# A change to a kernel

A Trainium2 kernel in Tile for eight cores. Each change is traced through the code before it is run; then its result is given, and at the end why.

## The inputs

From the reference program:

~~~python
D_MODEL = 1024
BATCH = 1
SEQ = 1024
DEPTH = 1
CHUNK = 64
MIX_WIDTH = D_MODEL
POOL_WIDTH = MIX_WIDTH // 2
POOL_WINDOWS = (2, 4, 8, 16)
POOL_GROUPS = len(POOL_WINDOWS)
POOL_GROUP_DIM = POOL_WIDTH // POOL_GROUPS
HGRN_WIDTH = MIX_WIDTH - POOL_WIDTH
HGRN_EXPAND = 128
HGRN_HEADS = HGRN_WIDTH // HGRN_EXPAND
HGRN_DK = HGRN_EXPAND
HGRN_DV = HGRN_WIDTH // HGRN_HEADS
IN_COLS = POOL_WIDTH + 4 * HGRN_WIDTH
D_FF = 2816
CONV_WIDTH = 3
LN_EPS = 1e-5
RMS_EPS = 1e-6
ALPHA = (2.0 * DEPTH) ** 0.25
BETA = (8.0 * DEPTH) ** -0.25
kernel_name = "hymba_pool_hgrn2_deepnorm_block"
_first_inputs = setup_float32
_narrow_inputs = setup_float32
~~~

The reference program's inputs, by name, type and shape, before any split over the cores:

~~~text
x: bfloat16 [1, 1024, 1024]
w_in: bfloat16 [1, 1024, 2560]
pool_w: bfloat16 [1, 4, 128, 128]
pool_scale: bfloat16 [1, 512]
hgrn_lb: bfloat16 [2, 512]
hgrn_gnorm: bfloat16 [1, 128]
w_out: bfloat16 [1, 1024, 1024]
ln1_g: bfloat16 [1, 1024]
ln1_b: bfloat16 [1, 1024]
w_up: bfloat16 [1, 1024, 5632]
conv_w: bfloat16 [1, 3, 5632]
conv_b: bfloat16 [1, 5632]
w_down: bfloat16 [1, 2816, 1024]
ln2_g: bfloat16 [1, 1024]
ln2_b: bfloat16 [1, 1024]
~~~

## The kernel

This version passes the check below. Parts that the changes do not touch are left out, as marked.

~~~python
import numpy as np
import ml_dtypes
from concourse import mybir
import concourse.bass as bass
from concourse.kernels.custom_comms.mesh import tile_mesh_allgather_device, tile_mesh_alltoall_device
A = mybir.ActivationFunctionType
O = mybir.AluOpType
BF = mybir.dt.bfloat16
F32 = mybir.dt.float32
U16 = mybir.dt.uint16
ds = bass.ds
G8 = [list(range(8))]
ALPHA = 2.0 ** 0.25
WINDOWS = (2, 4, 8, 16)
NLEV = 5
# ... lines 16 to 18 left out
def _global_consts():
    t = np.arange(128)
    tau = t[:, None]
    tt = t[None, :]
    def span(lo, hi):
        return ((tau > lo) & (tau <= hi)).astype(np.float32)
    r8 = (tt // 8) * 8 + 3
    mats = [np.eye(128, dtype=np.float32), span(r8, tt) - span(tt, r8)]
    masks = [((tau // 8 == tt // 8) & (tau <= tt)).astype(np.float32)]
    for H in (8, 16, 32, 64):
        s0 = (tt // (2 * H)) * 2 * H
        r = s0 + H - 1
        mats.append(np.where(tt > r, span(r, tt), span(tt, r)))
        masks.append(((tau >= s0) & (tau <= r) & (tt > r)).astype(np.float32))
    mats.append((tau <= tt).astype(np.float32))
    mats.append((tau > tt).astype(np.float32))
    return np.concatenate(mats + masks, axis=1).astype(ml_dtypes.bfloat16)
NMAT = 8
def _core_consts():
    out = np.zeros((8, 128, 5 * 128), np.float32)
    t = np.arange(128)
    for c in range(8):
        h, j = c // 2, c % 2
        w = WINDOWS[h]
        tau, tt = t[:, None], t[None, :]
        band = ((tau <= tt) & (tau > tt - w)).astype(np.float32)
        diag = band / w - np.eye(128)
        first = band / np.minimum(tt + 1, w) - np.eye(128)
        cross = ((tau - 128) > tt - w).astype(np.float32) / w
        halo = np.zeros((128, 128), np.float32)
        halo[:16] = cross[112:]
        out[c, :, 0:128] = first if j == 0 else diag
        out[c, :, 128:256] = diag
        out[c, :, 256:384] = cross
        out[c, :, 384:512] = 0.0 if j == 0 else halo
        out[c, :, 512:640] = halo
    return out.astype(ml_dtypes.bfloat16)
def _flags():
    f = np.zeros((8, 128, 2), np.float32)
    for c in range(8):
        f[c, :, 0] = c % 2
    return f
def kernel(tc, ins, outs):
    nc = tc.nc
    V, S, G, T = nc.vector, nc.scalar, nc.gpsimd, nc.tensor
    D = nc.sync
    pid = nc.partition_id()
    h = nc.snap(pid // 2)
    j = nc.snap(pid % 2)
    x, w_in = ins["x"], ins["w_in"]
    gc_d = nc.inline_tensor(_global_consts(), name="gconst")
    cc_d = nc.inline_tensor(_core_consts(), name="cconst")
    fl_d = nc.inline_tensor(_flags(), name="fconst")
    from contextlib import ExitStack
    with ExitStack() as es:
        cp = es.enter_context(tc.sbuf_pool(name="cp", bufs=1))
        wp = es.enter_context(tc.sbuf_pool(name="wp", bufs=2))
        ps = es.enter_context(tc.psum_pool(name="ps", bufs=1))
        xin = [cp.tile([128, 2, 1024], BF, name=f"xin{w}") for w in range(2)]
        xh = [cp.tile([16, 1024], BF, name=f"xh{w}") for w in range(2)]
        gcst = cp.tile([128, (NMAT + NLEV) * 128], BF, name="gcst")
        w_f = cp.tile([128, 8, 128], BF, name="w_f")
        w_qg = cp.tile([128, 8, 256], BF, name="w_qg")
        w_ix = cp.tile([128, 8, 256], BF, name="w_ix")
        lbB = cp.tile([128, 2, 128], BF, name="lbB")
        prm = cp.tile([12, 128], BF, name="prm")
        flg = cp.tile([128, 2], F32, name="flg")
        ccst = cp.tile([128, 5 * 128], BF, name="ccst")
        pw = cp.tile([128, 128], BF, name="pw")
        cw = cp.tile([8, 352], BF, name="cw")
        w_out = cp.tile([128, 8, 512], BF, name="w_outt")
        xres = cp.tile([128, 2, 512], BF, name="xres")
        w_up = cp.tile([128, 2, 8, 352], BF, name="w_upt")
        rowB = cp.tile([128, 4, 512], BF, name="rowB")
        w_dn = cp.tile([128, 8, 3, 512], BF, name="w_dnt")
        wiv = w_in[0].rearrange("(k p) n -> p k n", p=128)
        def load_win(dst, base):
            D.dma_start(out=dst, in_=wiv[:, :, ds(h * 128 + base, 128)])
        def load_x(w):
            off = j * 240 if w == 0 else j * 256 + 496
# ... lines 99 to 119 stand in the diff
        for part in range(2):
            D.dma_start(out=cw[4 * part:4 * part + 3, :], in_=ins["conv_w"][0, :, ds(pid * 352 + 2816 * part, 352)])
            D.dma_start(out=cw[4 * part + 3:4 * part + 4, :], in_=ins["conv_b"][:, ds(pid * 352 + 2816 * part, 352)])
        bulk = []
        def bulk_load(out, in_, lag=2):
            i_ = D.dma_start(out=out, in_=in_)
            if len(bulk) >= lag:
                tc.add_manual_dep(i_.ins, bulk[-lag].ins.name, mybir.DependencyInfo(mybir.DependencyClass.Sync, mybir.DependencyReason.DATA), reason="pace bulk loads")
            bulk.append(i_)
        wov = ins["w_out"][0].rearrange("(k p) n -> p k n", p=128)
        for k in range(0, 8, 4):
            bulk_load(w_out[:, k:k + 4], wov[:, k:k + 4, ds(j * 512, 512)])
        for w in range(2):
# ... lines 133 to 141 stand in the diff
        for r in range(0, 8, 4):
            for m in range(3):
                n = 128 if m < 2 else 96
                bulk_load(w_dn[:n, r:r + 4, m, :], wdv[128 * m:128 * m + n, r:r + 4, ds(j * 512, 512)])
        def mat(k, n=1):
            return gcst[:, k * 128:(k + n) * 128]
        ident = mat(0)
        ones_t = cp.tile([128, 128], BF, name="ones_t")
        V.memset(ones_t[:], 1.0)
        ones_m = ones_t[:]
        def mask(l):
            return gcst[:, (NMAT + l) * 128:(NMAT + l + 1) * 128].bitcast(U16).unsqueeze(1).to_broadcast([128, 2, 128])
# ... lines 154 to 205 stand in the diff
                    T.matmul(pf[:, b], lhsT=xT[:, k, 16 + 128 * b:144 + 128 * b], rhs=w_f[:, k], start=k == 0, stop=k == 7)
            fc = wp.tile([128, 2, 128], F32, name="fc", bufs=1)
            V.tensor_scalar(out=fc[:], in0=pf[:], scalar1=-40.0, scalar2=None, op0=O.max)
            e1 = wp.tile([128, 2, 128], F32, name="e1", bufs=1)
            S.activation(out=e1[:], in_=fc[:], func=A.Exp, scale=-1.0)
            L1 = wp.tile([128, 2, 128], F32, name="L1", bufs=1)
            S.activation(out=L1[:], in_=e1[:], func=A.Ln, bias=1.0)
            le = wp.tile([128, 2, 128], F32, name="le", bufs=1)
            V.tensor_tensor(out=le[:], in0=e1[:], in1=bc2(lbRow), op=O.mult)
            L2 = le
            S.activation(out=L2[:], in_=le[:], func=A.Ln, bias=1.0)
            sn = wp.tile([128, 2, 128], F32, name="sn", bufs=1)
# ... lines 218 to 233 stand in the diff
            S.activation(out=LT[:], in_=eT[:], func=A.Ln, bias=1.0)
# ... lines 235 to 269 stand in the diff
            T.matmul(pn[:, 1], lhsT=mat(7), rhs=lh[:, 1], start=True, stop=True)
            pd1 = ps.tile([128, 2], F32, name="pd1", tag="s1", bufs=4)
            T.matmul(pd1[:, 0:1], lhsT=lh[:, 0], rhs=ones_t[:, 0:1], start=True, stop=False)
            T.matmul(pd1[:, 0:1], lhsT=lh[:, 1], rhs=ones_t[:, 0:1], start=False, stop=True)
            dn = wp.tile([128, 2, 128], F32, name="dn", bufs=1)
# ... lines 275 to 285 stand in the diff
            for b in range(2):
                T.matmul(pS[:], lhsT=kh[:, b], rhs=v[:, b], start=b == 0, stop=b == 1)
# ... lines 288 to 294 stand in the diff
                T.matmul(pe[:, b, :], lhsT=lh[:, b], rhs=mat(1), start=True, stop=True)
            S.activation(out=E[:, 0, 0:256], in_=pe[:].rearrange("p b t -> p (b t)"), func=A.Exp)
            S.activation(out=E[:, 0, 256:512], in_=pe[:].rearrange("p b t -> p (b t)"), func=A.Exp, scale=-1.0)
            for bank in range(1, 4):
                pe = ps.tile([128, 2, 2, 128], F32, name="pe", tag="s1", bufs=4)
                if bank < 3:
                    for b in range(2):
                        T.matmul(pe[:, :, b, :], lhsT=lh[:, b], rhs=mat(2 * bank, 2).rearrange("p (l t) -> p l t", l=2), start=True, stop=True)
                else:
                    for b in range(2):
                        T.matmul(pe[:, 0, b, :], lhsT=lh[:, b], rhs=mat(6), start=True, stop=True)
                    T.matmul(pe[:, 1, 0, :], lhsT=lh[:, 0], rhs=mat(7), start=True, stop=True)
                    T.matmul(pe[:, 1, 1, :], lhsT=lh[:, 1], rhs=mat(6), start=True, stop=False)
                    T.matmul(pe[:, 1, 1, :], lhsT=lh[:, 0], rhs=ones_m, start=False, stop=True)
                S.activation(out=E[:, bank], in_=pe[:].rearrange("p l b t -> p (l b t)"), func=A.Exp)
            x8q = wp.tile([128, 256], BF, name="x8q", bufs=1)
            V.tensor_tensor(out=x8q[:], in0=q2[:], in1=E[:, 0, 0:256], op=O.mult)
            x8k = wp.tile([128, 256], BF, name="x8k", bufs=1)
            V.tensor_tensor(out=x8k[:], in0=kT[:], in1=E[:, 0, 256:512], op=O.mult)
            lev = [(x8k, x8q)]
            for li, H in enumerate((8, 16, 32, 64)):
                X = wp.tile([128, 256], BF, name=f"X{H}", bufs=1)
                Ev = E[:, 1 + li // 2, 256 * (li % 2):256 * (li % 2) + 256].rearrange("p (n s i) -> p n s i", s=2, i=H)
                Xv = X[:].rearrange("p (n s i) -> p n s i", s=2, i=H)
                V.tensor_tensor(out=Xv[:, :, 0], in0=kT[:].rearrange("p (n s i) -> p n s i", s=2, i=H)[:, :, 0], in1=Ev[:, :, 0], op=O.mult)
                V.tensor_tensor(out=Xv[:, :, 1], in0=q2[:].rearrange("p (n s i) -> p n s i", s=2, i=H)[:, :, 1], in1=Ev[:, :, 1], op=O.mult)
                lev.append((X, X))
            qP = wp.tile([128, 256], BF, name="qP", bufs=1)
            V.tensor_tensor(out=qP[:], in0=q2[:], in1=E[:, 3, 0:256], op=O.mult)
            kS = wp.tile([128, 128], BF, name="kS", bufs=1)
# ... lines 325 to 333 stand in the diff
                for b in range(2):
                    T.matmul(pl[:, b], lhsT=a_[:, 128 * b:128 * b + 128], rhs=b_[:, 128 * b:128 * b + 128], start=True, stop=True)
                V.copy_predicated(out=P[:], mask=mask(l), data=pl[:])
            p2 = ps.tile([128, 128], F32, name="p2", tag="s1", bufs=4)
# ... lines 338 to 344 stand in the diff
            T.matmul(pd[:, 1], lhsT=xp[:, 1], rhs=ccst[:, 128:256], start=True, stop=False)
# ... lines 346 to 358 stand in the diff
            sin = wp.tile([128, 128], BF, name="sin")
# ... lines 360 to 369 stand in the diff
                t1 = wp.tile([128, 128], F32, name="t1s", bufs=1)
                V.scalar_tensor_tensor(out=t1[:], in0=ss[:], scalar=dd[:], in1=s0, op0=O.mult, op1=O.add)
                V.scalar_tensor_tensor(out=sin[:], in0=t1[:], scalar=flg[:, 0:1], in1=ss[:], op0=O.mult, op1=O.add)
            po = ps.tile([128, 256], F32, name="po", tag="s1", bufs=4)
            T.matmul(po[:, 0:128], lhsT=v[:, 0], rhs=P[:, 0], start=True, stop=False)
            T.matmul(po[:, 0:128], lhsT=sin[:], rhs=qP[:, 0:128], start=False, stop=True)
            T.matmul(po[:, 128:256], lhsT=v[:, 1], rhs=P[:, 1], start=True, stop=False)
            T.matmul(po[:, 128:256], lhsT=v[:, 0], rhs=P2[:], start=False, stop=False)
            T.matmul(po[:, 128:256], lhsT=sin[:], rhs=qt[:], start=False, stop=True)
            o2 = wp.tile([128, 256], BF, name="o2", bufs=1)
# ... lines 380 to 396 stand in the diff
            sv = wp.tile([128, 2], F32, name=f"sv{nm}")
            V.bn_aggr(out=sv[:], in_=bs[:])
            sr = wp.tile([128, 8, 2], F32, name=f"sr{nm}")
            tile_mesh_allgather_device(tc, sr[:], sv[:], "R p f -> S p R f", replica_groups=G8, stream="n")
            yield
            pr = wp.tile([128, 2, 2], F32, name=f"pr{nm}")
            V.tensor_copy(out=pr[:], in_=sr[:, ds(2 * h, 2), :])
            q = wp.tile([128, 8], F32, name=f"nq{nm}")
            V.tensor_tensor(out=q[:, 0:2], in0=pr[:, 0], in1=pr[:, 1], op=O.add)
            V.tensor_tensor(out=q[:, 2:3], in0=pr[:, 0, 0:1], in1=pr[:, 1, 0:1], op=O.subtract)
            V.tensor_tensor(out=q[:, 3:4], in0=q[:, 2:3], in1=q[:, 2:3], op=O.mult)
            V.scalar_tensor_tensor(out=q[:, 4:5], in0=q[:, 3:4], scalar=0.5, in1=q[:, 1:2], op0=O.mult, op1=O.add)
            V.tensor_scalar(out=q[:, 5:6], in0=q[:, 0:1], scalar1=0.5, scalar2=None, op0=O.mult)
            S.activation(out=q[:, 6:7], in_=q[:, 4:5], func=A.Ln, scale=0.5, bias=eps[:, 1:2])
            S.activation(out=q[:, 7:8], in_=q[:, 6:7], func=A.Exp, scale=-0.5)
            zn = wp.tile([128, 512], BF, name=f"zn{nm}")
            V.tensor_scalar(out=zn[:], in0=z[:], scalar1=q[:, 5:6], scalar2=q[:, 7:8], op0=O.subtract, op1=O.mult)
            res[0] = zn
        def stage2(w, res):
            yrv = res["y", w]
            px = ps.tile([128, 512], F32, name="px", tag="m", bufs=1)
            for a in range(2):
                for hh in range(4):
                    T.matmul(px[:], lhsT=yrv[:, a, 2 * hh:2 * hh + 2, :].rearrange("p r i -> p (r i)"), rhs=w_out[:, 4 * a + hh, :], start=a + hh == 0, stop=a * 4 + hh == 7)
            z = wp.tile([128, 512], F32, name="z", bufs=1)
            V.scalar_tensor_tensor(out=z[:], in0=xres[:, w, :], scalar=ALPHA, in1=px[:], op0=O.mult, op1=O.add)
            r_ = {}
            yield from norm(z, "1", r_)
            zn = r_[0]
            hs = wp.tile([128, 4, 128], BF, name="hs")
            pz = ps.tile([128, 4, 128], BF, name="pz", tag="m", bufs=1)
# ... lines 428 to 434 stand in the diff
            G.tensor_tensor(out=hr[:], in0=zn[:], in1=rowB[:, 0], op=O.mult)
            hr2 = wp.tile([128, 512], F32, name="hr2")
            G.tensor_tensor(out=hr2[:], in0=hr[:], in1=rowB[:, 1], op=O.add)
            res["h", w] = hT
            res["r", w] = hr2
            yield
        tails = {}
        def stage3(w, res):
            hT = res["h", w]
            asend = wp.tile([128, 8, 3, 128], BF, name="asend", bufs=1)
            if True:
                G.memset(asend[96:128, :, 2, :], 0.0)
            accs = {}
            for m in range(3):
                n = 128 if m < 2 else 96
                for part in range(2):
                    pu = ps.tile([128, 512], F32, name="pu", tag="u", bufs=3)
                    for kt in range(8):
                        c_, k = kt // 4, kt % 4
                        rhs = hT[:, :, k, :].rearrange("p (b c) (j i) -> p c j b i", c=2, j=2)[:, c_]
                        T.matmul(pu[:n, :], lhsT=w_up[:, part, kt, 128 * m:128 * m + n], rhs=rhs, start=kt == 0, stop=kt == 7)
                    u = wp.tile([128, 514], BF, name="u", bufs=3)
                    if w == 0:
                        G.memset(u[:n, 0:2], 0.0)
                    else:
                        G.tensor_copy(out=u[:n, 0:2], in_=tails[m, part][:n, :])
                    S.copy(out=u[:n, 2:514], in_=pu[:n, :])
                    if w == 0:
                        tl = cp.tile([128, 2], BF, name=f"tl{m}{part}")
                        G.tensor_copy(out=tl[:n, :], in_=u[:n, 512:514])
                        tails[m, part] = tl
                    m2 = wp.tile([128, 512], BF, name="m2")
                    S.activation(out=m2[:n, :], in_=pu[:n, :], func=A.Identity, scale=cvp(m, part, 2), bias=cvp(m, part, 3))
                    m0 = wp.tile([128, 512], BF, name="m0")
                    (G if part == 1 else V).tensor_scalar(out=m0[:n, :], in0=u[:n, 0:512], scalar1=cvp(m, part, 0), scalar2=None, op0=O.mult)
                    m1 = wp.tile([128, 512], BF, name="m1")
                    V.tensor_scalar(out=m1[:n, :], in0=u[:n, 1:513], scalar1=cvp(m, part, 1), scalar2=None, op0=O.mult)
                    s_ = wp.tile([128, 512], BF, name="s_")
                    V.tensor_tensor(out=s_[:n, :], in0=m2[:n, :], in1=m1[:n, :], op=O.add)
                    ac = wp.tile([128, 512], BF, name=f"ac{part}", bufs=3)
                    V.tensor_tensor(out=ac[:n, :], in0=s_[:n, :], in1=m0[:n, :], op=O.add)
                    accs[m, part] = ac
                    yield
            for m in range(3):
                n = 128 if m < 2 else 96
                ga = wp.tile([128, 512], BF, name="ga")
                S.activation(out=ga[:n, :], in_=accs[m, 0][:n, :], func=A.Gelu_apprx_tanh)
                for jj in range(2):
                    o_ = asend[:n, :, m, 64 * jj:64 * jj + 64].rearrange("p (b c) i -> p b c i", c=2)
                    def dp(t_):
                        return t_[:n, 256 * jj:256 * jj + 256].rearrange("p (b i) -> p b i", b=4).unsqueeze(2).to_broadcast([n, 4, 2, 64])
                    V.tensor_tensor(out=o_, in0=dp(ga), in1=dp(accs[m, 1]), op=O.mult)
                yield
            arv = wp.tile([128, 8, 3, 128], BF, name="arv")
            tile_mesh_alltoall_device(tc, arv[:].rearrange("p r m t -> p r (m t)"), asend[:].rearrange("p r m t -> p r (m t)"), replica_groups=G8, stream="a")
            res["a", w] = arv
            yield
        def stage4(w, res):
            arv, hr2 = res["a", w], res["r", w]
            pz2 = ps.tile([128, 512], F32, name="pz2", tag="m", bufs=1)
            for R in range(8):
                for m in range(3):
                    n = 128 if m < 2 else 96
                    T.matmul(pz2[:], lhsT=arv[:n, R, m, :], rhs=w_dn[:n, R, m, :], start=R + m == 0, stop=R == 7 and m == 2)
            z2 = wp.tile([128, 512], F32, name="z2", bufs=1)
            V.scalar_tensor_tensor(out=z2[:], in0=hr2[:], scalar=ALPHA, in1=pz2[:], op0=O.mult, op1=O.add)
            r_ = {}
            yield from norm(z2, "2", r_)
            zn2 = r_[0]
            o1 = wp.tile([128, 512], BF, name="o1", bufs=1)
            V.tensor_tensor(out=o1[:], in0=zn2[:], in1=rowB[:, 2], op=O.mult)
            ob = wp.tile([128, 512], BF, name="ob")
            V.tensor_tensor(out=ob[:], in0=o1[:], in1=rowB[:, 3], op=O.add)
            oall = wp.tile([128, 8, 512], BF, name="oall", tag="big8")
            tile_mesh_allgather_device(tc, oall[:], ob[:], "R p f -> S p R f", replica_groups=G8, stream="o")
            for jj in range(2):
                dst = outs[0][0, 512 * w + 256 * jj:512 * w + 256 * jj + 256, :].rearrange("(b i) (c n) -> i b c n", b=4, c=2)
                D.dma_start(out=dst, in_=oall[64 * jj:64 * jj + 64].rearrange("p (b c) n -> p b c n", c=2))
            yield
        res = {}
        gens = {}
        stages = {1: stage1, 2: stage2, 3: stage3, 4: stage4}
# ... lines 517 to 536 stand in the diff
            adv(2, 1, 9)
            adv(3, 0, 9)
# ... lines 539 to 543 stand in the diff
~~~

## The check

Each version is built for the chip and then run in the instruction-level simulator with its race detector on. The run must end, and the outputs must be finite and agree with the reference within bounds. A version can fail by a data race, a semaphore race, a deadlock, NaN or inf, wrong values, a read of memory that it has not written, or a refusal by the build. The simulator fills memory that was never written with NaN and refuses most reads of bytes that still belong to an earlier tile. Tile gives a tile its slot at its first write; tiles of one tag take their slots in the order in which the code first writes them, while other ready work may be reordered; a deadlock over slots is found when the kernel is built.

## Change 1, to the kernel above

~~~diff
--- before.py
+++ after.py
@@ -99,21 +99,21 @@
             for b in range(2):
                 D.dma_start(out=xin[w][:, b], in_=x[0, ds(j * 256 + 512 * w + 128 * b, 128), :])
             D.dma_start(out=xh[w][:], in_=x[0, ds(off, 16), :])
+        S.dma_start(out=lbB[:], in_=ins["hgrn_lb"][:, ds(h * 128, 128)].unsqueeze(0).to_broadcast([128, 2, 128]))
         S.dma_start(out=gcst[:, 0:128], in_=gc_d[:, 0:128])
-        S.dma_start(out=lbB[:], in_=ins["hgrn_lb"][:, ds(h * 128, 128)].unsqueeze(0).to_broadcast([128, 2, 128]))
-        S.dma_start(out=prm[0:2, :], in_=ins["hgrn_lb"][:, ds(h * 128, 128)])
-        S.dma_start(out=prm[2:3, :], in_=ins["hgrn_gnorm"][:, :])
-        S.dma_start(out=prm[3:4, :], in_=ins["pool_scale"][:, ds(h * 128, 128)])
-        S.dma_start(out=prm[4:8, :], in_=ins["ln1_g"][0, ds(j * 512, 512)].rearrange("(k p) -> k p", p=128))
-        S.dma_start(out=prm[8:12, :], in_=ins["ln1_b"][0, ds(j * 512, 512)].rearrange("(k p) -> k p", p=128))
-        S.dma_start(out=flg[:], in_=fl_d[ds(pid, 1), :, :].rearrange("o p f -> (o p) f"))
         load_x(0)
         load_win(w_f[:], 1024)
+        D.dma_start(out=prm[0:2, :], in_=ins["hgrn_lb"][:, ds(h * 128, 128)])
+        D.dma_start(out=prm[2:3, :], in_=ins["hgrn_gnorm"][:, :])
+        D.dma_start(out=prm[3:4, :], in_=ins["pool_scale"][:, ds(h * 128, 128)])
+        D.dma_start(out=prm[4:8, :], in_=ins["ln1_g"][0, ds(j * 512, 512)].rearrange("(k p) -> k p", p=128))
+        D.dma_start(out=prm[8:12, :], in_=ins["ln1_b"][0, ds(j * 512, 512)].rearrange("(k p) -> k p", p=128))
+        load_win(w_ix[:, :, 0:128], 1536)
+        D.dma_start(out=gcst[:, 128:], in_=gc_d[:, 128:])
         load_win(w_qg[:, :, 0:128], 512)
-        D.dma_start(out=gcst[:, 128:], in_=gc_d[:, 128:])
-        load_win(w_ix[:, :, 0:128], 1536)
         load_win(w_qg[:, :, 128:256], 2048)
         load_win(w_ix[:, :, 128:256], 0)
+        D.dma_start(out=flg[:], in_=fl_d[ds(pid, 1), :, :].rearrange("o p f -> (o p) f"))
         D.dma_start(out=ccst[:], in_=cc_d[ds(pid, 1), :, :].rearrange("o p f -> (o p) f"))
         D.dma_start(out=pw[:], in_=ins["pool_w"][0, ds(h, 1), :, :].rearrange("o p f -> (o p) f"))
         load_x(1)
@@ -133,9 +133,9 @@
             for jj in range(2):
                 bulk_load(xres[64 * jj:64 * jj + 64, w, :], x[0, ds(h * 64 + 512 * w + 256 * jj, 64), ds(j * 512, 512)])
         wuv = ins["w_up"][0].rearrange("(k p) n -> p k n", p=128)
-        for k in range(0, 8, 4):
+        for k in range(0, 8, 2):
             for part in range(2):
-                bulk_load(w_up[:, part, k:k + 4], wuv[:, k:k + 4, ds(pid * 352 + 2816 * part, 352)])
+                bulk_load(w_up[:, part, k:k + 2], wuv[:, k:k + 2, ds(pid * 352 + 2816 * part, 352)])
         for k, nm in enumerate(("ln1_g", "ln1_b", "ln2_g", "ln2_b")):
             bulk_load(rowB[:, k, :], ins[nm][:, ds(j * 512, 512)].to_broadcast([128, 512]))
         wdv = ins["w_down"][0].rearrange("(r f) n -> f r n", f=352)
@@ -154,52 +154,62 @@
         eps = cp.tile([128, 3], F32, name="eps")
         V.memset(eps[:, 0:1], 1e-6)
         V.memset(eps[:, 1:2], 1e-5)
+        warm = cp.tile([1, 8], F32, name="warm")
         S.preload_act_table_set("natural_log_exp_and_others")
-        pp = ps.tile([128, 64], BF, name="pp", tag="m", bufs=1)
-        T.transpose(pp[:, 0:12], prm[:, :], ident[0:12, 0:12])
-        for m in range(3):
-            n = 128 if m < 2 else 96
-            T.transpose(pp[0:n, 16 + 8 * m:24 + 8 * m], cw[:, 128 * m:128 * m + n], ident[0:8, 0:8])
+        S.activation(out=warm[:, 0:2], in_=eps[0:1, 0:2], func=A.Exp)
+        def dense(n):
+            pw_ = ps.tile([128, 512], F32, name="pwarm", tag="u", bufs=3)
+            for _ in range(n):
+                T.matmul(pw_[:, 0:128], lhsT=ones_m, rhs=ones_m, start=True, stop=True)
+        def bc2(ap):
+            return ap.unsqueeze(1).to_broadcast([128, 2, 128])
+        lr_ = cp.tile([128, 4, 128], F32, name="lrow")
+        lbr = cp.tile([128, 2, 128], F32, name="lbr")
+        lw_ = cp.tile([128, 3, 128], F32, name="lw_")
+        lbRow, omlRow = lbr[:, 0], lbr[:, 1]
         prmT = cp.tile([128, 40], F32, name="prmT")
-        V.memset(prmT[:], 0.0)
-        V.tensor_copy(out=prmT[:, 0:12], in_=pp[:, 0:12])
-        V.tensor_copy(out=prmT[:, 16:32], in_=pp[:, 16:32])
-        V.tensor_copy(out=prmT[0:96, 32:40], in_=pp[0:96, 32:40])
+        lq = cp.tile([128, 6], F32, name="lq")
+        l1mlb = lq[:, 4:5]
+        def lb_rows():
+            V.tensor_tensor(out=lr_[:, 0], in0=lbB[:, 1], in1=lbB[:, 0], op=O.subtract)
+            V.tensor_scalar(out=lr_[:, 1], in0=lr_[:, 0], scalar1=40.0, scalar2=None, op0=O.min)
+            V.tensor_scalar(out=lw_[:, 0], in0=lr_[:, 0], scalar1=-1.0, scalar2=40.0, op0=O.mult, op1=O.min)
+            S.activation(out=lr_[:, 2], in_=lr_[:, 1], func=A.Exp)
+            S.activation(out=lw_[:, 1], in_=lw_[:, 0], func=A.Exp)
+            S.activation(out=lr_[:, 3], in_=lr_[:, 2], func=A.Ln, bias=1.0)
+            S.activation(out=lw_[:, 2], in_=lw_[:, 1], func=A.Ln, bias=1.0)
+            S.activation(out=lbr[:, 0], in_=lr_[:, 3], func=A.Exp, scale=-1.0)
+            S.activation(out=lbr[:, 1], in_=lw_[:, 2], func=A.Exp, scale=-1.0)
+        def params():
+            pp = ps.tile([128, 16], BF, name="pp", tag="m", bufs=1)
+            T.transpose(pp[:, 0:12], prm[:, :], ident[0:12, 0:12])
+            V.tensor_copy(out=prmT[:, 0:12], in_=pp[:, 0:12])
+            V.tensor_tensor(out=lq[:, 0:1], in0=prmT[:, 0:1], in1=prmT[:, 1:2], op=O.subtract)
+            V.tensor_scalar(out=lq[:, 1:2], in0=lq[:, 0:1], scalar1=40.0, scalar2=None, op0=O.min)
+            S.activation(out=lq[:, 2:3], in_=lq[:, 1:2], func=A.Exp)
+            S.activation(out=lq[:, 3:4], in_=lq[:, 2:3], func=A.Ln, bias=1.0)
+            V.tensor_scalar(out=lq[:, 4:5], in0=lq[:, 3:4], scalar1=-1.0, scalar2=None, op0=O.mult)
+        cwT = cp.tile([128, 24], F32, name="cwT")
+        def conv_params():
+            pp = ps.tile([128, 24], BF, name="ppc", tag="m", bufs=1)
+            for m in range(3):
+                n = 128 if m < 2 else 96
+                T.transpose(pp[0:n, 8 * m:8 * m + 8], cw[:, 128 * m:128 * m + n], ident[0:8, 0:8])
+            V.tensor_copy(out=cwT[:, 0:16], in_=pp[:, 0:16])
+            V.tensor_copy(out=cwT[0:96, 16:24], in_=pp[0:96, 16:24])
         def cvp(m, part, k):
             n = 128 if m < 2 else 96
-            return prmT[0:n, 16 + 8 * m + 4 * part + k:16 + 8 * m + 4 * part + k + 1]
-        lq = cp.tile([128, 6], F32, name="lq")
-        V.tensor_tensor(out=lq[:, 0:1], in0=prmT[:, 0:1], in1=prmT[:, 1:2], op=O.subtract)
-        V.tensor_scalar(out=lq[:, 1:2], in0=lq[:, 0:1], scalar1=40.0, scalar2=None, op0=O.min)
-        S.activation(out=lq[:, 2:3], in_=lq[:, 1:2], func=A.Exp)
-        S.activation(out=lq[:, 3:4], in_=lq[:, 2:3], func=A.Ln, bias=1.0)
-        V.tensor_scalar(out=lq[:, 4:5], in0=lq[:, 3:4], scalar1=-1.0, scalar2=None, op0=O.mult)
-        l1mlb = lq[:, 4:5]
-        lr_ = cp.tile([128, 4, 128], F32, name="lrow")
-        lbr = cp.tile([128, 2, 128], F32, name="lbr")
-        V.tensor_tensor(out=lr_[:, 0], in0=lbB[:, 1], in1=lbB[:, 0], op=O.subtract)
-        V.tensor_scalar(out=lr_[:, 1], in0=lr_[:, 0], scalar1=40.0, scalar2=None, op0=O.min)
-        S.activation(out=lr_[:, 2], in_=lr_[:, 1], func=A.Exp)
-        S.activation(out=lr_[:, 3], in_=lr_[:, 2], func=A.Ln, bias=1.0)
-        S.activation(out=lbr[:, 0], in_=lr_[:, 3], func=A.Exp, scale=-1.0)
-        lw_ = cp.tile([128, 3, 128], F32, name="lw_")
-        V.tensor_scalar(out=lw_[:, 0], in0=lr_[:, 0], scalar1=-1.0, scalar2=40.0, op0=O.mult, op1=O.min)
-        S.activation(out=lw_[:, 1], in_=lw_[:, 0], func=A.Exp)
-        S.activation(out=lw_[:, 2], in_=lw_[:, 1], func=A.Ln, bias=1.0)
-        S.activation(out=lbr[:, 1], in_=lw_[:, 2], func=A.Exp, scale=-1.0)
-        lbRow, omlRow = lbr[:, 0], lbr[:, 1]
-        def bc2(ap):
-            return ap.unsqueeze(1).to_broadcast([128, 2, 128])
+            return cwT[0:n, 8 * m + 4 * part + k:8 * m + 4 * part + k + 1]
         st_state = {}
         def stage1(w, res):
             xT = wp.tile([128, 8, 272], BF, name="xT")
-            pts = []
             for b in range(2):
                 pt = ps.tile([128, 8, 128], BF, name="pt", tag="s1", bufs=4)
                 for k in range(8):
                     T.transpose(pt[:, k, :], xin[w][:, b, 128 * k:128 * k + 128], ident)
                 V.tensor_copy(out=xT[:, 0:4, 16 + 128 * b:144 + 128 * b], in_=pt[:, 0:4])
                 S.copy(out=xT[:, 4:8, 16 + 128 * b:144 + 128 * b], in_=pt[:, 4:8])
+            yield "xT"
             pf = ps.tile([128, 2, 128], F32, name="pf", tag="s1", bufs=4)
             for b in range(2):
                 for k in range(8):
@@ -218,16 +228,14 @@
             G.tensor_tensor(out=sn[:], in0=fc[:], in1=L1[:], op=O.add)
             lh = wp.tile([128, 2, 128], BF, name="lh", bufs=1)
             V.tensor_tensor(out=lh[:], in0=L2[:], in1=L1[:], op=O.subtract)
-            yield
+            yield "f"
             pfT = ps.tile([128, 256], F32, name="pfT", tag="s1", bufs=4)
             for k in range(8):
                 T.matmul(pfT[:], lhsT=w_f[:, k], rhs=xT[:, k, 16:272], start=k == 0, stop=k == 7)
+            if w == 0:
+                params()
             fcT = wp.tile([128, 256], F32, name="fcT", bufs=1)
             V.tensor_scalar(out=fcT[:], in0=pfT[:], scalar1=-40.0, scalar2=None, op0=O.max)
-            pqg = ps.tile([128, 2, 256], F32, name="pqg", tag="s1", bufs=4)
-            for z in range(2):
-                for k in range(8):
-                    T.matmul(pqg[:, z], lhsT=w_qg[:, k, 128 * z:128 * z + 128], rhs=xT[:, k, 16:272], start=k == 0, stop=k == 7)
             eT = wp.tile([128, 256], F32, name="eT", bufs=1)
             S.activation(out=eT[:], in_=fcT[:], func=A.Exp, scale=-1.0)
             LT = eT
@@ -235,35 +243,14 @@
             sT = wp.tile([128, 256], F32, name="sT", bufs=1)
             G.tensor_tensor(out=sT[:], in0=fcT[:], in1=LT[:], op=O.add)
             kT = wp.tile([128, 256], BF, name="kT", bufs=1)
+            pi = ps.tile([128, 256], F32, name="pi", tag="s1", bufs=4)
+            for b in range(2):
+                for k in range(8):
+                    T.matmul(pi[:, 128 * b:128 * b + 128], lhsT=xT[:, k, 16 + 128 * b:144 + 128 * b], rhs=w_ix[:, k, 0:128], start=k == 0, stop=k == 7)
+            v = wp.tile([128, 2, 128], BF, name="v", bufs=1)
+            S.copy(out=v[:].rearrange("p b t -> p (b t)"), in_=pi[:])
             S.activation(out=kT[:], in_=sT[:], func=A.Exp, scale=-1.0, bias=l1mlb)
-            qc = wp.tile([128, 512], F32, name="qc", bufs=1)
-            V.tensor_scalar(out=qc[:], in0=pqg[:].rearrange("p z t -> p (z t)"), scalar1=-40.0, scalar2=None, op0=O.max)
-            S.activation(out=qc[:], in_=qc[:], func=A.Exp, scale=-1.0)
-            S.activation(out=qc[:], in_=qc[:], func=A.Ln, bias=1.0)
-            S.activation(out=qc[:], in_=qc[:], func=A.Exp, scale=-1.0)
-            qs = qc[:].rearrange("p (z t) -> p z t", z=2)
-            q2 = wp.tile([128, 256], BF, name="q2", bufs=1)
-            V.tensor_tensor(out=q2[:], in0=pqg[:, 0], in1=qs[:, 0], op=O.mult)
-            gate = wp.tile([128, 256], BF, name="gate")
-            V.scalar_tensor_tensor(out=gate[:], in0=pqg[:, 1], scalar=prmT[:, 2:3], in1=qs[:, 1], op0=O.mult, op1=O.mult)
-            yield
-            pth = ps.tile([128, 8, 16], BF, name="pth", tag="s1", bufs=4)
-            for k in range(8):
-                T.transpose(pth[:, k, :], xh[w][:, 128 * k:128 * k + 128], ident[0:16, 0:16])
-            V.tensor_copy(out=xT[:, :, 0:16], in_=pth[:])
-            pix = ps.tile([128, 2, 256], F32, name="pix", tag="s1", bufs=4)
-            for z in range(2):
-                for b in range(2):
-                    for k in range(8):
-                        T.matmul(pix[:, z, 128 * b:128 * b + 128], lhsT=xT[:, k, 16 + 128 * b:144 + 128 * b], rhs=w_ix[:, k, 128 * z:128 * z + 128], start=k == 0, stop=k == 7)
-            vx = wp.tile([128, 4, 128], BF, name="vx", bufs=1)
-            V.tensor_copy(out=vx[:].rearrange("p a b -> p (a b)"), in_=pix[:].rearrange("p a b -> p (a b)"))
-            v, xp = vx[:, 0:2], vx[:, 2:4]
-            pxh = ps.tile([16, 128], F32, name="pxh", tag="s1", bufs=4)
-            for k in range(8):
-                T.matmul(pxh[:], lhsT=xT[:, k, 0:16], rhs=w_ix[:, k, 128:256], start=k == 0, stop=k == 7)
-            xph = wp.tile([16, 128], BF, name="xph")
-            V.tensor_copy(out=xph[:], in_=pxh[:])
+            yield "i"
             pn = ps.tile([128, 2, 128], F32, name="pn", tag="s1", bufs=4)
             T.matmul(pn[:, 0], lhsT=mat(7), rhs=lh[:, 0], start=True, stop=False)
             T.matmul(pn[:, 0], lhsT=ones_m, rhs=lh[:, 1], start=False, stop=True)
@@ -275,11 +262,14 @@
             V.tensor_tensor(out=dn[:], in0=pn[:], in1=sn[:], op=O.subtract)
             en = dn
             S.activation(out=en[:], in_=dn[:], func=A.Exp)
-            kh = wp.tile([128, 2, 128], BF, name="kh", bufs=1)
-            V.tensor_tensor(out=kh[:], in0=en[:], in1=bc2(omlRow), op=O.mult)
             snd = wp.tile([128, 130], BF, name="snd")
             dt_ = wp.tile([128, 1], F32, name="dt_")
             S.activation(out=dt_[:], in_=pd1[:, 0:1], func=A.Exp)
+            kh = wp.tile([128, 2, 128], BF, name="kh", bufs=1)
+            V.tensor_tensor(out=kh[:], in0=en[:], in1=bc2(omlRow), op=O.mult)
+            pq = ps.tile([128, 256], F32, name="pq", tag="s1", bufs=4)
+            for k in range(8):
+                T.matmul(pq[:], lhsT=w_qg[:, k, 0:128], rhs=xT[:, k, 16:272], start=k == 0, stop=k == 7)
             V.tensor_copy(out=snd[:, 128:129], in_=dt_[:])
             V.tensor_tensor(out=snd[:, 129:130], in0=dt_[:], in1=snd[:, 128:129], op=O.subtract)
             pS = ps.tile([128, 128], F32, name="pS", tag="s1", bufs=4)
@@ -288,7 +278,14 @@
             V.tensor_copy(out=snd[:, 0:128], in_=pS[:])
             srv = wp.tile([128, 8, 130], BF, name="srv")
             tile_mesh_allgather_device(tc, srv[:], snd[:], "R p f -> S p R f", replica_groups=G8, stream="st")
-            yield
+            qc = wp.tile([128, 256], F32, name="qc", bufs=1)
+            V.tensor_scalar(out=qc[:], in0=pq[:], scalar1=-40.0, scalar2=None, op0=O.max)
+            S.activation(out=qc[:], in_=qc[:], func=A.Exp, scale=-1.0)
+            S.activation(out=qc[:], in_=qc[:], func=A.Ln, bias=1.0)
+            S.activation(out=qc[:], in_=qc[:], func=A.Exp, scale=-1.0)
+            q2 = wp.tile([128, 256], BF, name="q2", bufs=1)
+            V.tensor_tensor(out=q2[:], in0=pq[:], in1=qc[:], op=O.mult)
+            yield "st"
             E = wp.tile([128, 4, 512], BF, name="E", bufs=1)
             pe = ps.tile([128, 2, 128], F32, name="pe", tag="s1", bufs=4)
             for b in range(2):
@@ -325,9 +322,10 @@
             V.tensor_tensor(out=kS[:], in0=kT[:, 0:128], in1=E[:, 3, 256:384], op=O.mult)
             qt = wp.tile([128, 128], BF, name="qt", bufs=1)
             V.tensor_tensor(out=qt[:], in0=q2[:, 128:256], in1=E[:, 3, 384:512], op=O.mult)
-            yield
+            yield "X"
             P = wp.tile([128, 2, 128], BF, name="P")
             G.memset(P[:], 0.0)
+            pls = []
             for l in range(NLEV):
                 pl = ps.tile([128, 2, 128], F32, name="pl", tag="s1", bufs=4)
                 a_, b_ = lev[l]
@@ -338,7 +336,34 @@
             T.matmul(p2[:], lhsT=kS[:], rhs=qP[:, 128:256], start=True, stop=True)
             P2 = wp.tile([128, 128], BF, name="P2", bufs=1)
             S.copy(out=P2[:], in_=p2[:])
-            yield
+            yield "sc"
+            pg = ps.tile([128, 256], F32, name="pg", tag="s1", bufs=4)
+            for k in range(8):
+                T.matmul(pg[:], lhsT=w_qg[:, k, 128:256], rhs=xT[:, k, 16:272], start=k == 0, stop=k == 7)
+            gc_ = wp.tile([128, 256], F32, name="gc_", bufs=1)
+            V.tensor_scalar(out=gc_[:], in0=pg[:], scalar1=-40.0, scalar2=None, op0=O.max)
+            S.activation(out=gc_[:], in_=gc_[:], func=A.Exp, scale=-1.0)
+            S.activation(out=gc_[:], in_=gc_[:], func=A.Ln, bias=1.0)
+            S.activation(out=gc_[:], in_=gc_[:], func=A.Exp, scale=-1.0)
+            gate = wp.tile([128, 256], BF, name="gate")
+            V.scalar_tensor_tensor(out=gate[:], in0=pg[:], scalar=prmT[:, 2:3], in1=gc_[:], op0=O.mult, op1=O.mult)
+            yield "g"
+            pth = ps.tile([128, 8, 16], BF, name="pth", tag="s1", bufs=4)
+            for k in range(8):
+                T.transpose(pth[:, k, :], xh[w][:, 128 * k:128 * k + 128], ident[0:16, 0:16])
+            V.tensor_copy(out=xT[:, :, 0:16], in_=pth[:])
+            pxp = ps.tile([128, 2, 128], F32, name="pxp", tag="s1", bufs=4)
+            for b in range(2):
+                for k in range(8):
+                    T.matmul(pxp[:, b], lhsT=xT[:, k, 16 + 128 * b:144 + 128 * b], rhs=w_ix[:, k, 128:256], start=k == 0, stop=k == 7)
+            pxh = ps.tile([16, 128], F32, name="pxh", tag="s1", bufs=4)
+            for k in range(8):
+                T.matmul(pxh[:], lhsT=xT[:, k, 0:16], rhs=w_ix[:, k, 128:256], start=k == 0, stop=k == 7)
+            xp = wp.tile([128, 2, 128], BF, name="xp", bufs=1)
+            S.copy(out=xp[:], in_=pxp[:])
+            xph = wp.tile([16, 128], BF, name="xph")
+            S.copy(out=xph[:], in_=pxh[:])
+            yield "xp"
             pd = ps.tile([128, 2, 128], F32, name="pd", tag="s1", bufs=4)
             T.matmul(pd[:, 0], lhsT=xp[:, 0], rhs=ccst[:, 0:128] if w == 0 else ccst[:, 128:256], start=True, stop=False)
             T.matmul(pd[:, 0], lhsT=xph[:], rhs=ccst[0:16, 384:512] if w == 0 else ccst[0:16, 512:640], start=False, stop=True)
@@ -346,13 +371,14 @@
             T.matmul(pd[:, 1], lhsT=xp[:, 0], rhs=ccst[:, 256:384], start=False, stop=True)
             dT = wp.tile([128, 2, 128], BF, name="dT", bufs=1)
             S.copy(out=dT[:], in_=pd[:])
+            yield "pd"
             py = ps.tile([128, 256], F32, name="py", tag="s1", bufs=4)
             T.matmul(py[:], lhsT=pw[:], rhs=dT[:].rearrange("p b t -> p (b t)"), start=True, stop=True)
             ysend = wp.tile([128, 8, 2, 64], BF, name="ysend")
             def dup(ap):
                 return ap.rearrange("p (b i) -> p b i", b=4).unsqueeze(2).to_broadcast([128, 4, 2, 64])
             V.tensor_scalar(out=ysend[:, :, 0, :].rearrange("p (b c) i -> p b c i", c=2), in0=dup(py[:]), scalar1=prmT[:, 3:4], scalar2=None, op0=O.mult)
-            yield
+            yield "py"
             sv2 = wp.tile([128, 2, 130], BF, name="sv2")
             V.tensor_copy(out=sv2[:], in_=srv[:, ds(2 * h, 2), :])
             s0, s1 = sv2[:, 0, 0:128], sv2[:, 1, 0:128]
@@ -360,10 +386,6 @@
             dd = wp.tile([128, 1], F32, name="dd")
             if w == 0:
                 V.tensor_scalar(out=sin[:], in0=s0, scalar1=flg[:, 0:1], scalar2=None, op0=O.mult)
-                V.tensor_tensor(out=dd[:], in0=sv2[:, 1, 128:129], in1=sv2[:, 1, 129:130], op=O.add)
-                ss = wp.tile([128, 128], F32, name="ss")
-                V.scalar_tensor_tensor(out=ss[:], in0=s0, scalar=dd[:], in1=s1, op0=O.mult, op1=O.add)
-                st_state["S"] = ss
             else:
                 ss = st_state["S"]
                 V.scalar_tensor_tensor(out=dd[:], in0=sv2[:, 0, 128:129], scalar=-1.0, in1=sv2[:, 0, 129:130], op0=O.add, op1=O.add)
@@ -380,17 +402,23 @@
             S.activation(out=o2[:], in_=po[:], func=A.Square)
             pm = ps.tile([128, 256], F32, name="pm", tag="s1", bufs=4)
             T.matmul(pm[:], lhsT=ones_m, rhs=o2[:], start=True, stop=True)
+            yield "po"
             lr = wp.tile([128, 256], F32, name="lr", bufs=1)
             S.activation(out=lr[:], in_=pm[:], func=A.Ln, scale=1.0 / 128, bias=eps[:, 0:1])
             rs = wp.tile([128, 256], F32, name="rs", bufs=1)
             S.activation(out=rs[:], in_=lr[:], func=A.Exp, scale=-0.5)
             t2 = wp.tile([128, 256], BF, name="t2", bufs=1)
-            V.tensor_tensor(out=t2[:], in0=po[:], in1=rs[:], op=O.mult)
-            V.tensor_tensor(out=ysend[:, :, 1, :].rearrange("p (b c) i -> p b c i", c=2), in0=dup(t2[:]), in1=dup(gate[:]), op=O.mult)
+            V.tensor_tensor(out=t2[:], in0=po[:], in1=gate[:], op=O.mult)
+            V.tensor_tensor(out=ysend[:, :, 1, :].rearrange("p (b c) i -> p b c i", c=2), in0=dup(t2[:]), in1=dup(rs[:]), op=O.mult)
             yrv = wp.tile([128, 2, 8, 64], BF, name="yrv")
             tile_mesh_alltoall_device(tc, yrv[:], ysend[:], "R p S a i -> S p a R i", replica_groups=G8, stream="y")
             res["y", w] = yrv
-            yield
+            if w == 0:
+                V.tensor_tensor(out=dd[:], in0=sv2[:, 1, 128:129], in1=sv2[:, 1, 129:130], op=O.add)
+                ss = wp.tile([128, 128], F32, name="ss")
+                V.scalar_tensor_tensor(out=ss[:], in0=s0, scalar=dd[:], in1=s1, op0=O.mult, op1=O.add)
+                st_state["S"] = ss
+            yield "y"
         def norm(z, nm, res):
             bs = wp.tile([128, 6], F32, name=f"bs{nm}")
             V.bn_stats(out=bs[:], in_=z[:])
@@ -428,7 +456,10 @@
             for k in range(4):
                 T.transpose(pz[:, k], zn[:, 128 * k:128 * k + 128], ident)
             for k in range(4):
-                V.tensor_scalar(out=hs[:, k], in0=pz[:, k], scalar1=prmT[:, 4 + k:5 + k], scalar2=prmT[:, 8 + k:9 + k], op0=O.mult, op1=O.add)
+                if k % 2 == 0:
+                    V.tensor_scalar(out=hs[:, k], in0=pz[:, k], scalar1=prmT[:, 4 + k:5 + k], scalar2=prmT[:, 8 + k:9 + k], op0=O.mult, op1=O.add)
+                else:
+                    S.activation(out=hs[:, k], in_=pz[:, k], func=A.Identity, scale=prmT[:, 4 + k:5 + k], bias=prmT[:, 8 + k:9 + k])
             hT = wp.tile([128, 8, 4, 128], BF, name="hT", tag="big8")
             tile_mesh_allgather_device(tc, hT[:].rearrange("p r k t -> p r (k t)"), hs[:].rearrange("p k t -> p (k t)"), "R p f -> S p R f", replica_groups=G8, stream="h")
             hr = wp.tile([128, 512], BF, name="hr", bufs=1)
@@ -517,20 +548,27 @@
         def adv(st, w, n=1):
             if (st, w) not in gens:
                 gens[st, w] = stages[st](w, res)
-            for _ in range(n):
-                next(gens[st, w], None)
+            if isinstance(n, str):
+                while next(gens[st, w]) != n:
+                    pass
+            else:
+                for _ in range(n):
+                    next(gens[st, w], None)
         E_ = mybir.EngineType
         with tc.manual_schedule(engines={E_.PE, E_.Activation, E_.DVE}):
-            adv(1, 0, 4)
-            adv(1, 1, 1)
-            adv(1, 0, 2)
-            adv(1, 1, 1)
-            adv(1, 0, 9)
-            adv(1, 1, 2)
+            lb_rows()
+            dense(50)
+            adv(1, 0, "y")
+            adv(1, 1, "f")
             adv(2, 0, 1)
-            adv(1, 1, 2)
+            conv_params()
+            adv(1, 1, "st")
             adv(2, 0, 9)
-            adv(1, 1, 9)
+            adv(1, 1, "py")
+            adv(3, 0, 1)
+            adv(1, 1, "po")
+            adv(3, 0, 1)
+            adv(1, 1, "y")
             adv(3, 0, 1)
             adv(2, 1, 1)
             adv(3, 0, 2)
@@ -539,5 +577,6 @@
             adv(3, 1, 9)
             adv(4, 0, 1)
             adv(3, 1, 9)
+            S.preload_act_table_set("natural_log_exp_and_others")
             adv(4, 0, 9)
             adv(4, 1, 9)
~~~

### Trace

1. Hunks in diff order.
- Loads: `lbB` first on `S`. The `prm` and `flg` loads move from `S` to `D`, and `w_ix`, `gcst[:, 128:]` and `w_qg` are reordered.
- `w_up` loads: k step 4 becomes 2.
- Setup: adds `warm`, `dense` (PSUM tag "u"), `lb_rows`, `params` (tag "m"), `conv_params` (tag "m", new tile `cwT`); `prmT`'s memset goes; `cvp` reads `cwT`.
- Stage 1: `pqg` splits into `pq` and `pg`, `pix` into `pi` and `pxp`, `vx` into `v` and `xp`. The halo, gate and pool parts move later; yields get names.
- `ss` for w=0 moves after the "y" exchange; `rs` and `gate` swap places in the last two products.
- Stage 2: odd `hs[:, k]` move to `S`.
- Schedule: `adv` takes names; stage 3 of w=0 starts inside stage 1 of w=1; a second table preload is added.

2. Loads. Are all bytes still written? `prm` rows 0:2, 2:3, 3:4, 4:8 and 8:12 cover 12 rows. `gcst` 0:128 and 128: cover it. `w_ix[:, :, 0:128]` keeps base 1536 and 128:256 base 0; `w_qg` keeps 512 and 2048. `w_up` with k = 0, 2, 4, 6 and two parts gives 8 loads of `[128, 2, 352]`, covering k 0 to 7. The pacing names `bulk[-lag]`, two loads earlier, so its edges point only backwards. Nothing is lost and no cycle arises.

3. Warm-up. `warm[:, 0:2]` is Exp of `eps[0:1, 0:2]`; both columns come from the printed memsets, and `warm` is never read. `dense(50)` writes `pw_[:, 0:128]` from `ones_m`, set by `V.memset(ones_t[:], 1.0)`. Each matmul has start=True and the bank is never read. The Trainium skill's PSUM page says PSUM writes of matmuls land in issue order, so 50 overwrites are harmless. Banks: s1 4 + m 1 + u 3 = 8, unchanged.

4. `lb_rows`. Does any slice get read before it is written? `lr_` 0→1→2→3→`lbr[:, 0]`, and `lw_` 0→1→2→`lbr[:, 1]`. The formulas match the removed ones. It is called before the first `adv`, hence before `bc2(lbRow)` in `le` and `bc2(omlRow)` in `kh`. Written first.

5. `params`. `pp` is `[128, 16]` BF; a transpose of `prm` `[12, 128]` fills 0:12. The count is even, so by the Trainium skill's PSUM page no half-word after the last element is zeroed. `prmT[:, 0:12]` is then written. Later reads of `prmT` are columns 0, 1, 2, 3, 4 to 7 and 8 to 11, all below 12, so dropping the memset exposes nothing. `l1mlb` is `lq[:, 4:5]`, written in `params` before `kT` uses it as bias; w=1 reuses it.

6. `conv_params`. Columns 0:8, 8:16, 16:24 hold m = 0, 1, 2; m=2 fills partitions 0:96 only. The copies take `pp[:, 0:16]` and `pp[0:96, 16:24]`. Does `cvp` reach the unwritten 96:128 of m=2? It slices `cwT[0:n, ...]` with n = 96. The largest column is 8*2+4+3 = 23. The call precedes the first `adv(3, 0, 1)`. It closes.

7. Tag "m", one slot, in order: `pp`, `px`(0), `ppc`, `pz`(0), `px`(1), and so on. `px`(0)'s reader is the `z` product, traced inside `adv(2, 0, 1)` before its norm yield, so it precedes `ppc`. `ppc`'s readers precede `pz`. No holder waits on a later writer.

8. Tag "s1", four slots, engines PE, ACT and DVE in traced order. Does a fifth first write ever precede the reader that frees its slot?
- Start of stage 1: `pt`, `pt`, `pf`, `pfT`, `pi`, each read before the next ones need the slot (`fc`, `fcT`, `v`).
- Middle: `pn`, `pd1`, `pq`, `pS` are at most four together. `dn` and the `dt_` activation come before `pq`; `qc` and `q2` read `pq` before yield "st", so it is free before `pe`.
- `pe` ×4, `pl` ×5 and `p2` are each read in turn.
- Late: `pg`; `pth`; `pxp` and `pxh` together; `pd`; `py`; `po` and `pm` together. In w=1 `po` and `pm` stay live over `adv(3, 0, 1)`, which uses tag "u" and no s1 tile.
So the build has no slot cycle here.

9. Split projections. `pi` uses columns 128*b for b = 0, 1 in one bank. Group b=0 ends with k=7 before b=1's start clears the bits, so it is never added to again. `pxp` is the same. `v` is `[128, 2, 128]`, written whole through `S.copy`; `pS` and `po` read `v[:, b]`. `xp` is likewise whole before `pd`.

10. Late halo. Is `xT[:, :, 0:16]` read before `pth` is copied? `pf`, `pfT`, `pi`, `pq`, `pg` and `pxp` use columns from 16 up; only `pxh` uses 0:16, after the copy. It closes.

11. Gate and query. `qc` and `gc_` are `[128, 256]`, each the sigmoid by Exp, Ln, Exp in place. `q2` = pq·sigmoid; `gate` = pg·`prmT[:, 2:3]`·sigmoid. Same values as the old halves. Each vector instruction has one PSUM input (`pq`, `pg`, `po`), within the limit on the skill's PSUM page. `t2` = po·gate, then times `dup(rs[:])`: the product is only reassociated. `dup` gives `[128, 4, 2, 64]` for all operands.

12. Moved `ss`. `sv2`, `s0`, `s1` and `dd` are still bound after the exchange; the block writes `dd` then `ss`, and `st_state["S"]` is set before yield "y". w=1 reads it only on the way to "po", later. The norm's `name=f"sv{nm}"` also makes "sv2", but it is first written in stage 4, after both stage-1 uses.

13. `hs` split. Could `V` and `S` read the `pz` bank together? `pz` is one tile, and Tile serializes any same-bank pair of two engines within a tensor. `S.activation` takes `[128, 1]` F32 scale and bias from `prmT`. The four k slices are still all written, and the formula is scale·x + bias.

14. Schedule. Yields run xT, f, i, st, X, sc, g, xp, pd, py, po, y. `adv(1, 0, "y")` ends at the last name; w=1 asks for f, st, py, po, y in that order, so no StopIteration arises. Stage 3 w=0 needs `res["h", 0]`, set by `adv(2, 0, 9)`. It has 10 yields: 1+1+1+2 = 5 are taken, then 9 finish it, and `res["a", 0]` exists before `adv(4, 0, 1)`. All cores trace one order of exchanges; the helpers' bodies are not printed, so nothing is claimed of them. The added preload selects the Ln/Exp set before stage 4's norms.

15. SBUF. `cwT` (96 B) and `warm` (32 B) are new; `qc` halves while `gc_` takes the rest, and `v` and `xp` equal `vx`. Growth is negligible.

16. Weighing. No fault was found. The riskiest new accesses are `cvp`'s reads of `cwT`, closed by `return cwT[0:n, ...]`, and `po` held over the "po" yield, closed by stage 3 drawing only on tag "u". The version is expected to pass, the remaining doubt being the unseen exchange helpers under the new order.

Verdict before the run: it passes the check (chance of passing: 87 in 100).

### Result

The version passed the check.

## Why change 1 passed

A near version read memory that it had not written, or went out of bounds:

~~~text
concourse.bass_interp.WorkerFailure: Worker process crashed during simulation: 1 (exit code 1), 2 (exit code 1), 3 (exit code 1), 4 (exit code 1), 5 (exit code 1), 6 (exit code 1), 7 (exit code 1), 8 (exit code 1)
Worker 1 raised RuntimeError: Attempt to read data for sbuf tensor eps_213 (id: 26) accessed memory that's partially uninitialized
(The other workers' errors are in this exception's `raised`, and on stderr.)
~~~

From that version to this one:

~~~diff
--- before.py
+++ after.py
@@ -157,5 +157,5 @@
         warm = cp.tile([1, 8], F32, name="warm")
         S.preload_act_table_set("natural_log_exp_and_others")
-        S.activation(out=warm[:, 0:3], in_=eps[0:1, 0:3], func=A.Exp)
+        S.activation(out=warm[:, 0:2], in_=eps[0:1, 0:2], func=A.Exp)
         def dense(n):
             pw_ = ps.tile([128, 512], F32, name="pwarm", tag="u", bufs=3)
~~~

The narrowest place is the added warm-up activation. `eps` is declared as `eps = cp.tile([128, 3], F32, name="eps")`, but only two memsets are printed for it: `V.memset(eps[:, 0:1], 1e-6)` and `V.memset(eps[:, 1:2], 1e-5)`. No printed line writes column 2. The passing version reads `in_=eps[0:1, 0:2]`, which is exactly the written part of partition 0. The result goes to `warm[:, 0:2]`, and no printed line reads `warm`.

The near version differs in that one line. It reads `eps[0:1, 0:3]`, the declared width rather than the written width, and its message names the tile: "sbuf tensor eps_213 (id: 26) accessed memory that's partially uninitialized". "Partially" fits two written columns and one unwritten column.

The deciding rule comes from the check and the message: the simulator refuses an activation's read of memory that was not written, as here of `eps`, even where the value read is discarded. Tile's ordering gives no help here, because a column without a writer leaves nothing to wait for.

The other new or widened reads also stay inside written bytes. `prmT` is read only below column 12 after its full memset was dropped, and `cvp` limits `cwT` to `0:n` with n = 96 for m = 2.

On a chip. No chip run of this version is shown, and a pass in the simulator leaves that open.

The trace in hindsight. The forecast was right. Step 3 decided it: it matched both columns of `eps` to the printed memsets, although step 16 ranked other accesses as riskiest. Steps 5 and 6 close the same kind of risk for `prmT` and `cwT`.

Step 14's "It has 10 yields" holds: `stage3` yields 6 times in the `m`, `part` loops, 3 times in the gelu loop and once after the exchange, which is 10, and "1+1+1+2 = 5 are taken, then 9 finish it" places a call of 9 after these five, whose printed form is `adv(3, 0, 9)`; that agrees too. 

The order of the exchanges rested on helper bodies that are not printed; the pass settles it for the simulator.

To carry over. When a change adds a warm-up or dummy instruction that reads an existing tile, compare the slice it reads with the slices written before it, not with the tile's declared shape, even if its result is unused.
